# MoE expert loop: start credits for the slot and gathered-output semaphores, shifted waits on PE and ACT, and a trimmed PSUM reuse wait

A Trainium2 kernel in raw Bass, reviewed for correctness before it was run.

## The reference

~~~python
import jax, jax.numpy as jnp
from jax import lax
import numpy as np
D_MODEL = 1024
BATCH = 1
SEQ = 256
DEPTH = 2
DEC_BATCH = 8
DEC_SEQ = 8
PAST_LEN = 2048
PAGE_SIZE = 128
HEAD_DIM = 64
N_HEADS = 8
N_KV_HEADS = 2
GROUP = N_HEADS // N_KV_HEADS
ATTN_DIM = N_HEADS * HEAD_DIM
KV_DIM = N_KV_HEADS * HEAD_DIM
WINDOW = 128
ATTN_SCALE = HEAD_DIM ** -0.5
CONV_DIM = 256
CONV_WIDTH = 3
N_MEM = 256
MEM_HEADS = 4
MEM_DIM = MEM_HEADS * HEAD_DIM
N_BRANCH = 3
IN_DIM = ATTN_DIM + 2 * KV_DIM + 3 * CONV_DIM + MEM_DIM + N_BRANCH * D_MODEL
D_FF = 2816
N_EXPERTS = 8
TOP_K = 2
N_DENSE = (DEPTH + 1) // 2
N_MOE = DEPTH // 2
ALPHA = (2 * DEPTH) ** 0.25
BETA = (8 * DEPTH) ** -0.25
LN_EPS = 1e-5
kernel_name = "hybrid_swa_sink_shortconv_memxattn_moe_deepnorm_step"
def _layer_norm(x, g, b):
    xf = x.astype(jnp.float32)
    mu = jnp.mean(xf, axis=-1, keepdims=True)
    var = jnp.mean(jnp.square(xf - mu), axis=-1, keepdims=True)
    y = (xf - mu) * lax.rsqrt(var + LN_EPS) * g.astype(jnp.float32) + b.astype(jnp.float32)
    return y.astype(x.dtype)
def _split_in(z):
    sizes = (ATTN_DIM, KV_DIM, KV_DIM, CONV_DIM, CONV_DIM, CONV_DIM, MEM_DIM,
             D_MODEL, D_MODEL, D_MODEL)
    idx = np.cumsum(sizes)[:-1].tolist()
    return jnp.split(z, idx, axis=-1)
def _sink_softmax(s, sink):
    m = jnp.maximum(jnp.max(s, axis=-1, keepdims=True), sink)
    e = jnp.exp(s - m)
    return e / (jnp.sum(e, axis=-1, keepdims=True) + jnp.exp(sink - m))
def _window_attn_prompt(q, k, v, sink):
    b, s = q.shape[:2]
    nb = s // WINDOW
    qb = q.reshape(b, nb, WINDOW, N_KV_HEADS, GROUP, HEAD_DIM)
    kb = k.reshape(b, nb, WINDOW, N_KV_HEADS, HEAD_DIM)
    vb = v.reshape(b, nb, WINDOW, N_KV_HEADS, HEAD_DIM)
    def band(t):
        prev = jnp.concatenate([jnp.zeros_like(t[:, :1]), t[:, :-1]], axis=1)
        return jnp.concatenate([prev, t], axis=2)
    kband, vband = band(kb), band(vb)
    sc = jnp.einsum('bnqkgd,bnjkd->bnkgqj', qb, kband,
                    preferred_element_type=jnp.float32) * ATTN_SCALE
    qi = jnp.arange(WINDOW)[:, None]
    kj = jnp.arange(2 * WINDOW)[None, :]
    dist = qi + WINDOW - kj
    kpos = jnp.arange(nb)[:, None, None] * WINDOW + kj - WINDOW
    mask = (dist >= 0) & (dist < WINDOW) & (kpos >= 0)
    sc = jnp.where(mask[:, None, None], sc, -jnp.inf)
    p = _sink_softmax(sc, sink.astype(jnp.float32).reshape(N_KV_HEADS, GROUP, 1, 1))
    o = jnp.einsum('bnkgqj,bnjkd->bnqkgd', p.astype(v.dtype), vband)
    tail = min(WINDOW, s)
    return o.reshape(b, s, ATTN_DIM), k[:, s - tail:], v[:, s - tail:]
def _window_attn_sample(q, k, v, buf_k, buf_v, sink):
    b, t = q.shape[:2]
    nbuf = buf_k.shape[1]
    k_all = jnp.concatenate([buf_k, k], axis=1)
    v_all = jnp.concatenate([buf_v, v], axis=1)
    qg = q.reshape(b, t, N_KV_HEADS, GROUP, HEAD_DIM)
    sc = jnp.einsum('btkgd,bjkd->bkgtj', qg, k_all,
                    preferred_element_type=jnp.float32) * ATTN_SCALE
    dist = jnp.arange(t)[:, None] + nbuf - jnp.arange(nbuf + t)[None, :]
    mask = (dist >= 0) & (dist < WINDOW)
    sc = jnp.where(mask, sc, -jnp.inf)
    p = _sink_softmax(sc, sink.astype(jnp.float32).reshape(N_KV_HEADS, GROUP, 1, 1))
    o = jnp.einsum('bkgtj,bjkd->btkgd', p.astype(v.dtype), v_all)
    return o.reshape(b, t, ATTN_DIM), k_all[:, t:], v_all[:, t:]
def _short_conv(u_ext, w):
    t = u_ext.shape[1] - (CONV_WIDTH - 1)
    out = w[0] * u_ext[:, 0:t]
    for j in range(1, CONV_WIDTH):
        out = out + w[j] * u_ext[:, j:j + t]
    return out
def _mem_attn(qm, km, vm):
    sc = jnp.einsum('bshd,bmhd->bhsm', qm, km, preferred_element_type=jnp.float32) * ATTN_SCALE
    p = jax.nn.softmax(sc, axis=-1)
    o = jnp.einsum('bhsm,bmhd->bshd', p.astype(vm.dtype), vm)
    return o.reshape(qm.shape[0], qm.shape[1], MEM_DIM)
def _mixer(x, w_in, conv_w, sink, p_attn, p_conv, p_mem, w_o, mem_k, mem_v,
           buf_k, buf_v, buf_conv):
    b, t = x.shape[:2]
    q, k, v, h, g_b, g_c, qm, gate_a, gate_c, gate_m = _split_in(x @ w_in)
    q = q.reshape(b, t, N_HEADS, HEAD_DIM)
    k = k.reshape(b, t, N_KV_HEADS, HEAD_DIM)
    v = v.reshape(b, t, N_KV_HEADS, HEAD_DIM)
    if buf_k is None:
        o_a, nk, nv = _window_attn_prompt(q, k, v, sink)
        u_prev = jnp.zeros((b, CONV_WIDTH - 1, CONV_DIM), x.dtype)
    else:
        o_a, nk, nv = _window_attn_sample(q, k, v, buf_k, buf_v, sink)
        u_prev = buf_conv
    u_ext = jnp.concatenate([u_prev, g_c * h], axis=1)
    o_c = g_b * _short_conv(u_ext, conv_w)
    o_m = _mem_attn(qm.reshape(b, t, MEM_HEADS, HEAD_DIM), mem_k, mem_v)
    merged = (jax.nn.sigmoid(gate_a) * (o_a @ p_attn)
              + jax.nn.sigmoid(gate_c) * (o_c @ p_conv)
              + jax.nn.sigmoid(gate_m) * (o_m @ p_mem))
    new_conv = u_ext[:, u_ext.shape[1] - (CONV_WIDTH - 1):]
    return merged @ w_o, nk, nv, new_conv
def _swiglu(x, wg, wu, wd):
    return (jax.nn.silu(x @ wg) * (x @ wu)) @ wd
def _moe(x, w_router, b_router, wg, wu, wd):
    shp = x.shape
    xt = x.reshape(-1, D_MODEL)
    logits = jnp.dot(xt, w_router, preferred_element_type=jnp.float32) + b_router.astype(jnp.float32)
    top_v, top_i = lax.top_k(logits, TOP_K)
    top_w = jax.nn.softmax(top_v, axis=-1)
    gates = jnp.sum(jax.nn.one_hot(top_i, N_EXPERTS, dtype=jnp.float32) * top_w[..., None], axis=1)
    gates = gates.astype(x.dtype)
    y = jnp.zeros_like(xt)
    for e in range(N_EXPERTS):
        y = y + gates[:, e:e + 1] * _swiglu(xt, wg[e], wu[e], wd[e])
    return y.reshape(shp)
def _ffn(x, l, ffn_w_gate, ffn_w_up, ffn_w_down, router_w, router_b,
         exp_w_gate, exp_w_up, exp_w_down):
    i = l // 2
    if l % 2 == 0:
        return _swiglu(x, ffn_w_gate[i], ffn_w_up[i], ffn_w_down[i])
    return _moe(x, router_w[i], router_b[i], exp_w_gate[i], exp_w_up[i], exp_w_down[i])
def setup_inputs(seed: int = 0) -> dict:
    key = jax.random.key(seed)
    ks = jax.random.split(key, 32)
    f32 = jnp.float32
    def nrm(k, shape, scale):
        return jax.random.normal(k, shape, f32) * scale
    win_buf = min(WINDOW, PAST_LEN)
    return {
        "x_prompt": nrm(ks[0], (BATCH, SEQ, D_MODEL), 1.0),
        "x_sample": nrm(ks[1], (DEC_BATCH, DEC_SEQ, D_MODEL), 1.0),
        "mem_prompt": nrm(ks[2], (BATCH, N_MEM, D_MODEL), 1.0),
        "cache_win_k": nrm(ks[3], (DEPTH, DEC_BATCH, win_buf, N_KV_HEADS, HEAD_DIM), 1.0),
        "cache_win_v": nrm(ks[4], (DEPTH, DEC_BATCH, win_buf, N_KV_HEADS, HEAD_DIM), 1.0),
        "cache_conv": nrm(ks[5], (DEPTH, DEC_BATCH, CONV_WIDTH - 1, CONV_DIM), 1.0),
        "cache_mem_k": nrm(ks[6], (DEPTH, DEC_BATCH, N_MEM, MEM_HEADS, HEAD_DIM), 1.0),
        "cache_mem_v": nrm(ks[7], (DEPTH, DEC_BATCH, N_MEM, MEM_HEADS, HEAD_DIM), 1.0),
        "w_in": nrm(ks[8], (DEPTH, D_MODEL, IN_DIM), D_MODEL ** -0.5),
        "conv_w": nrm(ks[9], (DEPTH, CONV_WIDTH, CONV_DIM), CONV_WIDTH ** -0.5),
        "sink": nrm(ks[10], (DEPTH, N_HEADS), 1.0),
        "p_attn": nrm(ks[11], (DEPTH, ATTN_DIM, D_MODEL), ATTN_DIM ** -0.5),
        "p_conv": nrm(ks[12], (DEPTH, CONV_DIM, D_MODEL), CONV_DIM ** -0.5),
        "p_mem": nrm(ks[13], (DEPTH, MEM_DIM, D_MODEL), MEM_DIM ** -0.5),
        "w_o": nrm(ks[14], (DEPTH, D_MODEL, D_MODEL), BETA * D_MODEL ** -0.5),
        "w_mem_k": nrm(ks[15], (DEPTH, D_MODEL, MEM_DIM), D_MODEL ** -0.5),
        "w_mem_v": nrm(ks[16], (DEPTH, D_MODEL, MEM_DIM), D_MODEL ** -0.5),
        "ln1_g": 1.0 + nrm(ks[17], (DEPTH, D_MODEL), 0.02),
        "ln1_b": nrm(ks[18], (DEPTH, D_MODEL), 0.02),
        "ln2_g": 1.0 + nrm(ks[19], (DEPTH, D_MODEL), 0.02),
        "ln2_b": nrm(ks[20], (DEPTH, D_MODEL), 0.02),
        "ffn_w_gate": nrm(ks[21], (N_DENSE, D_MODEL, D_FF), D_MODEL ** -0.5),
        "ffn_w_up": nrm(ks[22], (N_DENSE, D_MODEL, D_FF), D_MODEL ** -0.5),
        "ffn_w_down": nrm(ks[23], (N_DENSE, D_FF, D_MODEL), BETA * D_FF ** -0.5),
        "router_w": nrm(ks[24], (N_MOE, D_MODEL, N_EXPERTS), D_MODEL ** -0.5),
        "router_b": nrm(ks[25], (N_MOE, N_EXPERTS), 0.01),
        "exp_w_gate": nrm(ks[26], (N_MOE, N_EXPERTS, D_MODEL, D_FF), D_MODEL ** -0.5),
        "exp_w_up": nrm(ks[27], (N_MOE, N_EXPERTS, D_MODEL, D_FF), D_MODEL ** -0.5),
        "exp_w_down": nrm(ks[28], (N_MOE, N_EXPERTS, D_FF, D_MODEL), BETA * D_FF ** -0.5),
    }
def reference(x_prompt, x_sample, mem_prompt, cache_win_k, cache_win_v, cache_conv,
              cache_mem_k, cache_mem_v, w_in, conv_w, sink, p_attn, p_conv, p_mem, w_o,
              w_mem_k, w_mem_v, ln1_g, ln1_b, ln2_g, ln2_b, ffn_w_gate, ffn_w_up,
              ffn_w_down, router_w, router_b, exp_w_gate, exp_w_up, exp_w_down):
    xp, xs = x_prompt, x_sample
    wk_p, wv_p, cv_p, mk_p, mv_p, wk_s, wv_s, cv_s = [], [], [], [], [], [], [], []
    b, n_mem = mem_prompt.shape[:2]
    for l in range(DEPTH):
        mk = (mem_prompt @ w_mem_k[l]).reshape(b, n_mem, MEM_HEADS, HEAD_DIM)
        mv = (mem_prompt @ w_mem_v[l]).reshape(b, n_mem, MEM_HEADS, HEAD_DIM)
        mix, nk, nv, nc = _mixer(xp, w_in[l], conv_w[l], sink[l], p_attn[l], p_conv[l],
                                 p_mem[l], w_o[l], mk, mv, None, None, None)
        xp = _layer_norm(ALPHA * xp + mix, ln1_g[l], ln1_b[l])
        xp = _layer_norm(ALPHA * xp + _ffn(xp, l, ffn_w_gate, ffn_w_up, ffn_w_down, router_w,
                                           router_b, exp_w_gate, exp_w_up, exp_w_down),
                         ln2_g[l], ln2_b[l])
        wk_p.append(nk); wv_p.append(nv); cv_p.append(nc); mk_p.append(mk); mv_p.append(mv)
        mix, nk, nv, nc = _mixer(xs, w_in[l], conv_w[l], sink[l], p_attn[l], p_conv[l],
                                 p_mem[l], w_o[l], cache_mem_k[l], cache_mem_v[l],
                                 cache_win_k[l], cache_win_v[l], cache_conv[l])
        xs = _layer_norm(ALPHA * xs + mix, ln1_g[l], ln1_b[l])
        xs = _layer_norm(ALPHA * xs + _ffn(xs, l, ffn_w_gate, ffn_w_up, ffn_w_down, router_w,
                                           router_b, exp_w_gate, exp_w_up, exp_w_down),
                         ln2_g[l], ln2_b[l])
        wk_s.append(nk); wv_s.append(nv); cv_s.append(nc)
    return (xp, xs, jnp.stack(wk_p), jnp.stack(wv_p), jnp.stack(cv_p), jnp.stack(mk_p),
            jnp.stack(mv_p), jnp.stack(wk_s), jnp.stack(wv_s), jnp.stack(cv_s))
_drawn_inputs = setup_inputs
def setup_inputs(seed=0):
    import zlib
    import numpy as np
    out = dict(_drawn_inputs(seed))
    spreads = {}
    factors = {'sink': 8.0, 'router_b': 4.855}
    for name, (base, spread) in spreads.items():
        noise = np.random.default_rng([zlib.crc32(name.encode()), seed]).standard_normal(out[name].shape)
        drawn = base * np.exp(spread * noise) if base else spread * noise
        out[name] = __import__('jax').numpy.asarray(drawn.astype(out[name].dtype))
    for name, factor in factors.items():
        out[name] = (out[name] * factor).astype(out[name].dtype)
    return out
~~~

## The kernel before

This version passed the check below.

Parts that the change does not touch are left out, as marked.

~~~python
from contextlib import ExitStack
import concourse.bass as bass
from concourse import mybir
F32 = mybir.dt.float32
F32R = mybir.dt.float32r
I32 = mybir.dt.int32
U32 = mybir.dt.uint32
ALU = mybir.AluOpType
ACT = mybir.ActivationFunctionType
AX = mybir.AxisListType.X
P = 128
D = 1024
KD = D // P
NP = 256
NB = 8
TS = 8
NS = NB * TS
T = NP + NS
HD = 64
NEG = -1.0e30
SCALE = HD ** -0.5
ALPHA = 4 ** 0.25
EPS = 1e-5
FF = 2816
NBLK = FF // 256
NE = 8
ROUNDS = 3
UNIT = 2048
RING = 6
HI_RING = 3
RING_MOE = 11
AHEAD = HI_RING - 1
FIN_BANK = (0, 1, 2, 3, 6, 7)
TILES = ((0, 128), (128, 128), (256, 64))
Z_COLS = ([0, 256, 512, 768, 1024, 1280, 1536]
# ... lines 36 to 44 left out
STREAM = ([(k, l, 0) for l in range(2) for k in ("mk", "mv")]
          + layer_units(0) + ffn_units() + layer_units(1))
N_DENSE = len(STREAM)
UNIT_OF = {u: n for n, u in enumerate(STREAM)}
EXPERT = [("g", 0), ("u", 0)]
# ... lines 50 to 52 left out
NX = len(EXPERT)
# ... lines 54 to 58 left out
LD_BASE = list(_at)
JOBS = [("smem", 0), ("pmem", 0), ("pmem", 1), ("smem", 1),
        ("pwin", (0, 0)), ("pwin", (0, 1)), ("pwin", (1, 0)), ("pwin", (1, 1)), ("swin", 0)]
NJ = len(JOBS)
SEGMENT_HEADS = (0, 2, 1, 3)
# ... lines 64 to 94 left out
SLOTS = slots(0)
EVENTS = [x[1:] for w in sorted(SLOTS) for x in SLOTS[w] if x[0] == "event"]
N_EVENTS = len(EVENTS)
EVENT_NO = {e: n for n, e in enumerate(EVENTS)}
OUTS = []
# ... lines 100 to 108 left out
OUT_NO = {o: n for n, o in enumerate(OUTS)}
# ... lines 110 to 115 left out
OUT_MIDS = _mid
MERGES = [o for o in OUTS if o[0] in ("pconv", "pmem", "pattn")]
MERGE_NO = {o: n for n, o in enumerate(MERGES)}
def build_trunk(nc, A, O):
    with ExitStack() as ctx:
# ... lines 121 to 136 left out
        def sem(name):
            return ctx.enter_context(nc.semaphore(name))
# ... lines 139 to 209 left out
        ygh = take("ygh", [P, D], F32R)
        ygl = take("ygl", [P, D], F32R)
        sil = take("sil", [P, 2, 256])
        hf = take("hf", [P, 2, 256])
# ... lines 214 to 216 left out
        slot_next = take("slot_next", [P, T], F32R)
        slot_cur = take("slot_cur", [P, T], F32R)
        gs_next = take("gs_next", [P, 1])
        gs_cur = take("gs_cur", [P, 1])
# ... lines 221 to 246 left out
        ps = ctx.enter_context(nc.psum_tensor("ps", [P, 8, 512], F32))
        ps_sc = ps[:, 4:6, :].rearrange("p b (s w) -> p (b s) w", w=256)
        ps_tr = ps[:, 6:8, :]
        MEAN, VAR = 4, 5
# ... lines 251 to 254 left out
        zeroed = sem("zeroed")
        slot_ok = sem("slot_ok")
        ld_x = sem("ld_x")
        ld_vec = sem("ld_vec")
# ... lines 259 to 319 left out
        e_silu = sem("e_silu")
        e_h = sem("e_h")
        e_tr = sem("e_tr")
        e_hi = sem("e_hi")
        e_lo = sem("e_lo")
        y_hi = sem("y_hi")
        y_lo = sem("y_lo")
        fin_tr = sem("fin_tr")
        fin_cp = sem("fin_cp")
# ... lines 329 to 362 left out
        def _(sp):
# ... lines 364 to 389 left out
            sp.wait_ge(rt_total, 1)
            total = sp.value_load(total_i[0:1, 0:1], min_val=NE, max_val=ROUNDS * NE)
            with sp.Fori(NE - 1, total) as step:
                for n in range(NX):
                    expert_unit(step, step % NE, n)
            for n in range(AHEAD):
                expert_unit(total, 0, n)
        @block.gpsimd
        def _(pool):
# ... lines 399 to 495 left out
        CONSTS = 7
        CONST_LOADS = 18 * 16
        @block.scalar
        def _(act):
# ... lines 500 to 659 left out
                        if work[0] == "pv":
                            o_copy(l, work[1])
                        elif work[0] == "event":
                            event_copy(l, work[1:])
                        else:
                            exps(l, work[1])
                    if u[0] == "pattn":
                        for f in range(4 * u[2], 4 * u[2] + 4):
                            act.wait_ge(merge_done, l * len(MERGES) + MERGE_NO[("pattn", f)] + 1)
                            act.activation(xh[:, f, :], merged[:, f, :], ACT.Copy, scale=0.5).then_inc(mh_done, 1)
            mixer(0)
            layer_norm(0, True, 0)
            for i in range(NBLK):
                for half in range(2):
                    hi(UNIT_OF[("fg" if half == 0 else "fu", 0, i)] + AHEAD)
                    if half == 0 and i >= 1:
                        act.wait_ge(ff_h, i)
                        act.activation(hTh[:, 2 * i - 2:2 * i, :], hfull[:, (i - 1) % 2, :, :], ACT.Copy).then_inc(ff_hi, 1)
                    if half == 1:
                        act.wait_ge(unit_done, UNIT_OF[("fg", 0, i)] + 1)
                        if i >= 2:
                            act.wait_ge(ff_h, i - 1)
                        act.activation(silu[:, i % 2, :, :], ps[:, 4 * (i % 2):4 * (i % 2) + 2, 0:T], ACT.Silu).then_inc(ff_silu, 1)
            act.wait_ge(ff_h, NBLK)
            act.activation(hTh[:, 2 * NBLK - 2:2 * NBLK, :], hfull[:, (NBLK - 1) % 2, :, :], ACT.Copy).then_inc(ff_hi, 1)
            for i in range(NBLK):
                hi(UNIT_OF[("fd", 0, i)] + AHEAD)
            layer_norm(1, True, 32)
            mixer(1)
            layer_norm(2, False, 8)
            def hi_moe(step, n):
                s = n % RING_MOE
                act.wait_ge(ld[s], step * (16 * (NX // RING_MOE)) + (LD_BASE[s] + 16 * (n // RING_MOE + 1)))
                act.wait_ge(unit_done, step * NX + (N_DENSE + n - HI_RING + 1))
                act.activation(high[(N_DENSE + n) % HI_RING][:, :], raw_moe[s][:, :], ACT.Copy).then_inc(hi_done, 1)
            for k in range(6):
                t0, tn = TILES[k // 2]
                act.wait_ge(xt_mm, k + 1)
                act.activation(xtokh[0:tn, k // 2, 512 * (k % 2):512 * (k % 2) + 512], ps[0:tn, 2 + k, :],
                               ACT.Copy).then_inc(xt_hi, 1)
            for t in range(3):
                act.wait_ge(rt_top, t + 1)
                tn = TILES[t][1]
                act.activation(pair[0:tn, t, 1:2], pair[0:tn, t, 0:1], ACT.Exp).then_inc(rt_exp, 1)
            for n in range(AHEAD):
                hi_moe(0, n)
            def gathered_hi(first):
                for c in range(4):
                    act.wait_ge(side_mm, first + (c + 1))
                    act.activation(xeh[:, 2 * c:2 * c + 2, :], ps[:, 6 + c % 2, 0:256].rearrange("p (f s) -> p f s", s=P),
                                   ACT.Copy).then_inc(xe_hi, 1)
            gathered_hi(0)
            act.wait_ge(rt_total, 1)
            total = act.value_load(total_i[0:1, 0:1], min_val=NE, max_val=ROUNDS * NE)
            with act.Fori(0, total) as step:
                for n, (kind, i) in enumerate(EXPERT):
                    hi_moe(step, n + AHEAD)
                    if kind == "g" and i >= 1:
                        act.wait_ge(e_tr, step * NBLK + i)
                        act.activation(heh[:, (i - 1) % 2, :, :], ps[:, 4 + (i - 1) % 2, 0:256]
                                       .rearrange("p (f s) -> p f s", s=P), ACT.Copy).then_inc(e_hi, 1)
                    if kind == "u":
                        act.wait_ge(unit_done, step * NX + (N_DENSE + n + 1))
                        act.activation(sil[:, i % 2, :], ps[:, 2 + i % 2, 0:256], ACT.Silu).then_inc(e_silu, 1)
                    if kind == "d" and i == NBLK - 2:
                        gathered_hi(step * 14 + 14)
                        act.wait_ge(e_tr, step * NBLK + NBLK)
                        act.activation(heh[:, (NBLK - 1) % 2, :, :], ps[:, 4 + (NBLK - 1) % 2, 0:256]
                                       .rearrange("p (f s) -> p f s", s=P), ACT.Copy).then_inc(e_hi, 1)
                    if kind == "d" and i == NBLK - 1:
                        act.wait_ge(unit_done, step * NX + (N_DENSE + NX))
                        act.wait_ge(slot_ok, step + 1)
                        act.activation(ygh[:, :], ps[:, 0:2, :].rearrange("p b n -> p (b n)"), ACT.Copy,
                                       scale=gs_cur[:, 0:1]).then_inc(y_hi, 1)
            layer_norm(3, False, 40)
        @block.vector
        def _(dve):
            links = [0]
            def link(ins):
                links[0] += 1
                ins.then_inc(chain, 1)
                dve.wait_ge(chain, links[0])
            def lo(n):
                if n >= N_DENSE:
                    return
                dve.wait_ge(hi_done, n + 1)
                dve.tensor_tensor(low[n % RING][:, :], raw[n % RING][:, :],
                                  high[n % HI_RING][:, :].bitcast(F32), ALU.subtract).then_inc(lo_done, 1)
            dve.wait_ge(const, CONSTS)
            link(dve.tensor_scalar(row_i[:, 1:2], row_i[:, 0:1], 7, None, ALU.bitwise_and))
            link(dve.tensor_scalar(row_i[:, 2:3], row_i[:, 0:1], 5, None, ALU.logical_shift_right))
            link(dve.tensor_copy(row_f[:, 0:2], row_i[:, 1:3]))
            link(dve.tensor_copy(iota_f[:, :], iota_i[:, :]))
            for bg in range(2):
                first, last_key = row_f[:, 2:3], row_f[:, 3:4]
                link(dve.tensor_scalar(mask_dec[:, bg, 0:128], iota_f[:, :], row_f[:, 0:1], NEG, ALU.is_le, ALU.mult))
                link(dve.tensor_scalar(first, row_f[:, 1:2], 8.0, 32.0 * bg, ALU.mult, ALU.add))
                link(dve.tensor_tensor(last_key, first, row_f[:, 0:1], ALU.add))
                link(dve.tensor_scalar(mask_dec[:, bg, 128:192], iota_f[:, 0:64], first, NEG, ALU.is_lt, ALU.mult))
                link(dve.tensor_scalar(small[:, 0:64], iota_f[:, 0:64], last_key, NEG, ALU.is_gt, ALU.mult))
                link(dve.tensor_tensor(mask_dec[:, bg, 128:192], mask_dec[:, bg, 128:192], small[:, 0:64], ALU.add))
            dve.wait_ge(ld_const, CONST_LOADS)
            link(dve.tensor_scalar(sink_p[:, :, :], sink_p[:, :, :], -1.0, None, ALU.mult))
            link(dve.tensor_scalar(sink_s[:, :, :], sink_s[:, :, :], -1.0, None, ALU.mult))
            for k in range(10):
                dve.wait_ge(start_tr, k + 1)
                t, f = (k // 2, 4 * (k % 2)) if k < 6 else ((k - 6) // 2, 4 * (k % 2))
                t0, tn = TILES[t]
                src = ps[:, k % 8, :].rearrange("p (f t) -> p f t", t=P)[:, :, 0:tn]
                high_part, low_part = (xh, xl) if k < 6 else (mTh, mTl)
                dve.wait_ge(start_hi, k + 1)
                if k < 6:
                    dve.tensor_copy(x[:, f:f + 4, t0:t0 + tn], src)
                dve.tensor_tensor(low_part[:, f:f + 4, t0:t0 + tn], src,
                                  high_part[:, f:f + 4, t0:t0 + tn].bitcast(F32), ALU.subtract).then_inc(start_lo, 1)
            for n in range(AHEAD):
                lo(n)
            dve.wait_ge(start_tr, 11)
            dve.tensor_copy(vecs[:, :], ps[:, 2, 0:76]).then_inc(vconst, 1)
            for n in range(4):
                lo(n + AHEAD)
                l, is_v = n // 2, n % 2
                dve.wait_ge(unit_done, n + 1)
                dve.tensor_copy((mv if is_v else mtok)[:, l, :, :],
                                ps[:, 3 if n % 2 == 0 else 6, :].rearrange("p (t c) -> p t c", c=256)).then_inc(mem_cp, 1)
            def scores(l, j):
                kind, idx = JOBS[j]
                n, w = job_shape(kind, idx)
                dve.wait_ge(sc_mm, l * NJ + j + 1)
                if l * NJ + j >= 1:
                    e = ("probs", (j - 1) % NJ, 0)
                    dve.wait_ge(tr_mm, (l if j else l - 1) * N_EVENTS + EVENT_NO[e] + 1)
                nmax, shift = small[:, 8:8 + n], small[:, 12:12 + n]
                if kind in ("smem", "pmem"):
                    link(dve.tensor_scalar(sc[:, 0:n, 0:w], ps_sc[:, 0:n, 0:w], SCALE, None, ALU.mult))
                    link(dve.tensor_reduce(small[:, 0:n], sc[:, 0:n, 0:w], AX, ALU.max))
                    dve.tensor_scalar(nmax, small[:, 0:n], -1.0, None, ALU.mult).then_inc(sc_cp, 1)
                    return
                if kind == "pwin":
                    mask = mask_win[:, 256 - w:256].unsqueeze(1).to_broadcast([P, n, w])
                    nsink = sink_p[:, l, 4 * idx[1]:4 * idx[1] + 4]
                    link(dve.scalar_tensor_tensor(sc[:, 0:n, 0:w], ps_sc[:, 0:n, 0:w], SCALE, mask, ALU.mult, ALU.add))
                else:
# ... lines 803 to 894 left out
                    dve.tensor_tensor(x[:, f, :], x[:, f, :], ps[:, MEAN, 0:T], ALU.subtract).then_inc(centered, 1)
                dve.wait_ge(std_done, L + 1)
                dve.reciprocal(std[:, :], std[:, :]).then_inc(rstd_done, 1)
                dve.wait_ge(rstd_done, L + 1)
                for f in range(KD):
                    dve.tensor_tensor(x[:, f, :], x[:, f, :], std[:, :], ALU.mult).then_inc(normed, 1)
                if split:
                    for f in range(KD):
                        dve.wait_ge(x_done, KD * L + f + 1)
                        dve.tensor_tensor(xl[:, f, :], x[:, f, :], xh[:, f, :].bitcast(F32), ALU.subtract).then_inc(xl_done, 1)
            def mixer(l):
                for i, u in enumerate(layer_units(l)):
                    lo(UNIT_OF[u] + AHEAD)
                    if u == ("z", l, 6):
                        conv(l)
                    if u == ("z", l, 8):
                        dve.wait_ge(och_done, l + 1)
                        dve.tensor_tensor(ocl[:, :, :], hbc[:, 4:6, :], och[:, :, :].bitcast(F32), ALU.subtract).then_inc(ocl_done, 1)
                        dve.wait_ge(ocl_done, l + 1)
                    if u == ("z", l, 6):
                        last_rows(l)
                    if u[0] in ("pconv", "pmem"):
                        for f in range(KD):
                            merge(l, u[0], f)
                    for work in SLOTS.get(i, ()):
                        if work[0] == "pv":
                            o_low(l, work[1])
                        elif work[0] == "scores":
                            scores(l, work[1])
                            normalise(l, work[1])
                    if u[0] == "pattn":
                        for f in range(4 * u[2], 4 * u[2] + 4):
                            merge(l, "pattn", f)
                            dve.wait_ge(mh_done, KD * l + f + 1)
                            dve.scalar_tensor_tensor(xl[:, f, :], merged[:, f, :], 0.5, xh[:, f, :].bitcast(F32),
                                                     ALU.mult, ALU.subtract).then_inc(ml_done, 1)
                    if u[0] == "wo":
                        residual(l, 2 * u[2])
                        residual(l, 2 * u[2] + 1)
            mixer(0)
            layer_norm(0, True)
            def ffn_low(i):
                dve.wait_ge(ff_hi, i + 1)
                dve.tensor_tensor(hTl[:, 2 * i:2 * i + 2, :], hfull[:, i % 2, :, :],
                                  hTh[:, 2 * i:2 * i + 2, :].bitcast(F32), ALU.subtract).then_inc(ff_lo, 1)
            for i in range(NBLK):
                lo(UNIT_OF[("fg", 0, i)] + AHEAD)
                if i >= 1:
                    ffn_low(i - 1)
                lo(UNIT_OF[("fu", 0, i)] + AHEAD)
                dve.wait_ge(ff_silu, i + 1)
                dve.wait_ge(unit_done, UNIT_OF[("fu", 0, i)] + 1)
                if i >= 2:
                    dve.wait_ge(ff_lo, i - 1)
                dve.tensor_tensor(hfull[:, i % 2, :, :], silu[:, i % 2, :, :],
                                  ps[:, 4 * (i % 2) + 2:4 * (i % 2) + 4, 0:T], ALU.mult).then_inc(ff_h, 1)
            ffn_low(NBLK - 1)
            for i in range(NBLK):
                lo(UNIT_OF[("fd", 0, i)] + AHEAD)
            for k, f in enumerate((4, 5, 6, 7, 0, 1, 2, 3)):
                if k < KD - 1:
                    dve.wait_ge(down_mm, k + 1)
                else:
                    dve.wait_ge(unit_done, UNIT_OF[("fd", 0, NBLK - 1)] + 1)
                dve.scalar_tensor_tensor(x[:, f, :], x[:, f, :], ALPHA, ps[:, f, 0:T], ALU.mult, ALU.add).then_inc(resid, 1)
            layer_norm(1, True)
            mixer(1)
            layer_norm(2, False)
            dve.wait_ge(x_done, KD * 3)
            dve.memset(pos[:, :, :], 1.0e6)
            dve.memset(gates[:, :, :], 0.0)
            link(dve.memset(slot_cur[:, :].bitcast(F32), 0.0))
            link(dve.memset(ygh[:, :].bitcast(F32), 0.0))
            link(dve.memset(ygl[:, :].bitcast(F32), 0.0))
            for k in range(6):
                t0, tn = TILES[k // 2]
                dve.wait_ge(xt_hi, k + 1)
                cols = slice(512 * (k % 2), 512 * (k % 2) + 512)
                dve.tensor_tensor(xtokl[0:tn, k // 2, cols], ps[0:tn, 2 + k, :],
                                  xtokh[0:tn, k // 2, cols].bitcast(F32), ALU.subtract).then_inc(xt_lo, 1)
            dve.wait_ge(ld_const, CONST_LOADS + 32)
            dve.wait_ge(rt_mm, 1)
            for t, (t0, tn) in enumerate(TILES):
                r = slice(0, tn)
                link(dve.tensor_tensor(logit[r, t, :], ps[r, 0, 8 * t:8 * t + 8], rb[r, :], ALU.add))
                link(dve.max(top[r, t, :], logit[r, t, :]))
                link(dve.max_index(topi[r, t, :], top[r, t, :], logit[r, t, :]))
                dve.tensor_tensor(pair[r, t, 0:1], top[r, t, 1:2], top[r, t, 0:1], ALU.subtract).then_inc(rt_top, 1)
                link(dve.tensor_copy(topf[r, t, :], topi[r, t, :]))
                link(dve.tensor_scalar(oh1[r, t, :], iota_f[r, 0:8], topf[r, t, 0:1], None, ALU.is_equal))
                link(dve.tensor_scalar(oh2[r, t, :], iota_f[r, 0:8], topf[r, t, 1:2], None, ALU.is_equal))
                dve.tensor_tensor(chosen[r, t, :], oh1[r, t, :], oh2[r, t, :], ALU.add).then_inc(rt_sel, 1)
            for t, (t0, tn) in enumerate(TILES):
                r = slice(0, tn)
                dve.wait_ge(rt_exp, t + 1)
                link(dve.tensor_scalar(pair[r, t, 2:3], pair[r, t, 1:2], 1.0, None, ALU.add))
                link(dve.reciprocal(pair[r, t, 2:3], pair[r, t, 2:3]))
                link(dve.tensor_tensor(pair[r, t, 3:4], pair[r, t, 1:2], pair[r, t, 2:3], ALU.mult))
                link(dve.tensor_scalar(oh1[r, t, :], oh1[r, t, :], pair[r, t, 2:3], None, ALU.mult))
                link(dve.tensor_scalar(oh2[r, t, :], oh2[r, t, :], pair[r, t, 3:4], None, ALU.mult))
                for k in range(ROUNDS):
                    link(dve.tensor_tensor(gates[r, t, NE * k:NE * k + NE], oh1[r, t, :], oh2[r, t, :], ALU.add))
            dve.wait_ge(rt_rank, 1)
            for t, (t0, tn) in enumerate(TILES):
                r = slice(0, tn)
                link(dve.scalar_tensor_tensor(posm[r, t, :], chosen[r, t, :], -65536.0, ps[r, 1, 8 * t:8 * t + 8],
                                              ALU.mult, ALU.add))
                for k in range(ROUNDS):
                    link(dve.tensor_scalar(pos[r, t, NE * k:NE * k + NE], posm[r, t, :], 65536.0 - 128.0 * k, None, ALU.add))
            link(dve.tensor_reduce(cnt[:, 0:1], ps[:, 1, 24:32], AX, ALU.max))
            link(dve.tensor_scalar(cnt[:, 1:2], cnt[:, 0:1], 128.0, float(NE), ALU.is_gt, ALU.mult))
            link(dve.tensor_scalar(cnt[:, 2:3], cnt[:, 0:1], 256.0, float(NE), ALU.is_gt, ALU.mult))
            link(dve.tensor_tensor(cnt[:, 3:4], cnt[:, 1:2], cnt[:, 2:3], ALU.add))
            link(dve.tensor_scalar(cnt[:, 3:4], cnt[:, 3:4], float(NE), None, ALU.add))
            dve.tensor_copy(total_i[:, :], cnt[:, 3:4]).then_inc(rt_total, 1)
            link(dve.tensor_scalar(x[:, :, :], x[:, :, :], ALPHA, None, ALU.mult))
            def lo_moe(step, n):
                dve.wait_ge(hi_done, step * NX + (N_DENSE + n + 1))
                s = n % RING_MOE
                dve.tensor_tensor(low_moe[s][:, :], raw_moe[s][:, :],
                                  high[(N_DENSE + n) % HI_RING][:, :].bitcast(F32), ALU.subtract).then_inc(lo_done, 1)
            def one_hot(step):
                for t, (t0, tn) in enumerate(TILES):
                    dve.tensor_scalar(onehot[0:tn, t, :], iota_f[0:tn, :], pos[0:tn, t, bass.ds(step, 1)], None, ALU.is_equal)
                dve.tensor_copy(gcol[:, :].unsqueeze(2), gates[:, :, bass.ds(step, 1)]).then_inc(oh_done, 1)
            def gathered_lo(first, round_hi):
                for c in range(4):
                    dve.wait_ge(xe_hi, round_hi + (c + 1))
                    dve.tensor_copy(xel[:, 2 * c:2 * c + 2, :], ps[:, 6 + c % 2, 256:512].rearrange("p (f s) -> p f s", s=P)
                                    ).then_inc(side_cp, 1)
                dve.wait_ge(side_mm, first + 5)
                dve.tensor_copy(slot_next[:, :], ps[:, 6, 0:T]).then_inc(side_cp, 1)
                dve.wait_ge(side_mm, first + 6)
                dve.tensor_copy(gs_next[:, :], ps[:, 7, 0:1]).then_inc(side_cp, 1)
            def add_back(first):
                for f in range(KD):
                    dve.wait_ge(side_mm, first + (f + 1))
                    dve.tensor_tensor(x[:, f, :], x[:, f, :], ps[:, 6 + f % 2, 0:T], ALU.add).then_inc(side_cp, 1)
            one_hot(0)
            for n in range(AHEAD):
                lo_moe(0, n)
            gathered_lo(0, 0)
            dve.wait_ge(rt_total, 1)
            total = dve.value_load(total_i[0:1, 0:1], min_val=NE, max_val=ROUNDS * NE)
            links_before, links[0] = links[0], 0
            with dve.Fori(0, total) as step:
                for n, (kind, i) in enumerate(EXPERT):
                    lo_moe(step, n + AHEAD)
# ... lines 1043 to 1046 left out
                    if kind == "u":
                        dve.wait_ge(e_silu, step * NBLK + (i + 1))
                        dve.tensor_tensor(hf[:, i % 2, :], sil[:, i % 2, :], ps[:, 2 + i % 2, 256:512], ALU.mult).then_inc(e_h, 1)
                        if i == 0:
                            add_back(step * 14 + 6)
                            dve.tensor_copy(slot_cur[:, :], slot_next[:, :])
                            dve.tensor_copy(gs_cur[:, :], gs_next[:, :]).then_inc(slot_ok, 1)
                        if i == NBLK // 2:
                            one_hot(step + 1)
# ... lines 1056 to 1061 left out
                    if kind == "d" and i == NBLK - 1:
                        dve.wait_ge(y_hi, step + 1)
                        dve.scalar_tensor_tensor(ygl[:, :], ps[:, 0:2, :].rearrange("p b n -> p (b n)"), gs_cur[:, 0:1],
                                                 ygh[:, :].bitcast(F32), ALU.mult, ALU.subtract).then_inc(y_lo, 1)
            assert links[0] == 0
            links[0] = links_before
            add_back(total * 14 + 6)
            layer_norm(3, False)
            for k in range(6):
# ... lines 1071 to 1075 left out
        def _(pe):
# ... lines 1077 to 1292 left out
            DOWN = (4, 5, 6, 7, 0, 1, 2, 3)
# ... lines 1294 to 1324 left out
            layer_norm(1, None, DOWN)
            mixer(1)
            layer_norm(2, None, range(KD))
            pe.wait_ge(x_done, KD * 3)
            pe.wait_ge(ld_const, CONST_LOADS + 32)
            for t, (t0, tn) in enumerate(TILES):
                for k in range(KD):
                    last = pe.matmul(ps[0:tn, 0, 8 * t:8 * t + 8], x[:, k, t0:t0 + tn], rw[:, k, :],
                                     start=k == 0, stop=k == KD - 1)
            last.then_inc(rt_mm, 1)
            for k in range(6):
                t0, tn = TILES[k // 2]
                for f in range(4):
                    last = pe.transpose(ps[0:tn, 2 + k, 128 * f:128 * f + 128], x[:, 4 * (k % 2) + f, t0:t0 + tn], ident[:, :])
                last.then_inc(xt_mm, 1)
            pe.wait_ge(rt_sel, 3)
            pe.wait_ge(const, CONSTS + 1)
            for t, (t0, tn) in enumerate(TILES):
                for m in range(t):
                    pe.matmul(ps[0:tn, 1, 8 * t:8 * t + 8], ones[:, 0:tn], chosen[:, m, :], start=m == 0, stop=False)
                pe.matmul(ps[0:tn, 1, 8 * t:8 * t + 8], before[0:tn, 0:tn], chosen[0:tn, t, :], start=t == 0, stop=True)
            for t, (t0, tn) in enumerate(TILES):
                last = pe.matmul(ps[:, 1, 24:32], ones[0:tn, :], chosen[0:tn, t, :], start=t == 0, stop=t == 2)
            last.then_inc(rt_rank, 1)
            def gather(first, round_no):
                pe.wait_ge(oh_done, round_no)
                for c in range(4):
                    if not (type(first) is int and first + c < 2):
                        pe.wait_ge(side_cp, first + (c - 1))
                    for part, tok in enumerate((xtokh, xtokl)):
                        for f in range(2):
                            out = ps[:, 6 + c % 2, 256 * part + 128 * f:256 * part + 128 * f + 128]
                            for t, (t0, tn) in enumerate(TILES):
                                cols = slice(128 * (2 * c + f), 128 * (2 * c + f) + 128)
                                last = pe.matmul(out, tok[0:tn, t, cols], onehot[0:tn, t, :], start=t == 0, stop=t == 2)
                    last.then_inc(side_mm, 1)
                pe.wait_ge(side_cp, first + 3)
                for t, (t0, tn) in enumerate(TILES):
                    last = pe.transpose(ps[:, 6, t0:t0 + tn], onehot[0:tn, t, :].bitcast(F32), ident[0:tn, 0:tn])
                last.then_inc(side_mm, 1)
                pe.wait_ge(side_cp, first + 4)
                for t, (t0, tn) in enumerate(TILES):
                    last = pe.matmul(ps[:, 7, 0:1], onehot[0:tn, t, :].bitcast(F32), gcol[0:tn, t:t + 1], start=t == 0, stop=t == 2)
                last.then_inc(side_mm, 1)
            def scatter(first):
                for f in range(KD):
                    pe.wait_ge(side_cp, first + (f - 1))
                    cols = slice(128 * f, 128 * f + 128)
                    out = ps[:, 6 + f % 2, 0:T]
                    pe.matmul(out, ygh[:, cols], slot_cur[:, :], start=True, stop=False)
                    pe.matmul(out, ygl[:, cols], slot_cur[:, :], start=False, stop=True).then_inc(side_mm, 1)
            pe.wait_ge(xt_lo, 6)
            gather(0, 1)
            pe.wait_ge(rt_total, 1)
            total = pe.value_load(total_i[0:1, 0:1], min_val=NE, max_val=ROUNDS * NE)
            pe.wait_ge(side_cp, 6)
            with pe.Fori(0, total) as step:
                def block_transposed(i):
                    pe.wait_ge(e_h, step * NBLK + (i + 1))
                    for f in range(2):
                        last = pe.transpose(ps[:, 4 + i % 2, 128 * f:128 * f + 128], hf[:, i % 2, 128 * f:128 * f + 128], ident[:, :])
                    last.then_inc(e_tr, 1)
                for n, (kind, i) in enumerate(EXPERT):
                    pe.wait_ge(lo_done, step * NX + (N_DENSE + n + 1))
                    wh, wl = high[(N_DENSE + n) % HI_RING], low_moe[n % RING_MOE]
                    if kind == "d":
                        if i == NBLK - 1:
                            gather(step * 14 + 14, step + 2)
                            block_transposed(i)
                        pe.wait_ge(e_lo, step * NBLK + (i + 1))
                        if i == 0:
                            pe.wait_ge(y_lo, step)
                        for k in range(2):
                            for half in range(2):
                                c = slice(D * k + 512 * half, D * k + 512 * half + 512)
                                out = ps[:, half, :]
                                pe.matmul(out, heh[:, i % 2, k, :], wh[:, c], start=i == 0 and k == 0, stop=False)
                                pe.matmul(out, heh[:, i % 2, k, :], wl[:, c], start=False, stop=False)
                                last = pe.matmul(out, hel[:, i % 2, k, :], wh[:, c], start=False,
                                                 stop=i == NBLK - 1 and k == 1)
                        last.then_inc(unit_done, 1)
                        continue
                    if kind == "g":
                        if i == 0:
                            pe.wait_ge(side_cp, step * 14 + 6)
                        if i >= 2:
                            pe.wait_ge(e_h, step * NBLK + (i - 1))
                        else:
                            pe.wait_ge(e_h, step * NBLK)
                    half = 0 if kind == "g" else 1
                    out = ps[:, 2 + i % 2, 256 * half:256 * half + 256]
                    for k in range(KD):
                        c = slice(256 * k, 256 * k + 256)
                        pe.matmul(out, xeh[:, k, :], wh[:, c], start=k == 0, stop=False)
                        pe.matmul(out, xeh[:, k, :], wl[:, c], start=False, stop=False)
                        last = pe.matmul(out, xel[:, k, :], wh[:, c], start=False, stop=k == KD - 1)
                    last.then_inc(unit_done, 1)
                    if kind == "g" and i >= 1:
                        block_transposed(i - 1)
                    if (kind, i) == ("u", 0):
                        pe.wait_ge(slot_ok, step)
                        pe.wait_ge(y_lo, step)
                        scatter(step * 14 + 6)
            pe.wait_ge(slot_ok, total)
            pe.wait_ge(y_lo, total)
            scatter(total * 14 + 6)
            pe.wait_ge(side_cp, total * 14 + 14)
            layer_norm(3, 1, range(KD))
            for k in range(6):
                t0, tn = TILES[k // 2]
                if k == 0:
                    pe.wait_ge(x_done, KD * 4)
                for f in range(4):
                    last = pe.transpose(ps[0:tn, FIN_BANK[k], 128 * f:128 * f + 128],
                                        x[:, 4 * (k % 2) + f, t0:t0 + tn], ident[:, :])
                last.then_inc(fin_tr, 1)
_INS = ["x_prompt", "x_sample", "mem_prompt", "cache_win_k", "cache_win_v", "cache_conv", "cache_mem_k",
        "cache_mem_v", "w_in", "conv_w", "sink", "p_attn", "p_conv", "p_mem", "w_o", "w_mem_k", "w_mem_v",
        "ln1_g", "ln1_b", "ln2_g", "ln2_b", "ffn_w_gate", "ffn_w_up", "ffn_w_down", "router_w", "router_b",
        "exp_w_gate", "exp_w_up", "exp_w_down"]
_OUTS = [("y_prompt", (1, 256, 1024)), ("y_sample", (8, 8, 1024)),
         ("win_k_prompt", (2, 1, 128, 2, 64)), ("win_v_prompt", (2, 1, 128, 2, 64)),
         ("conv_prompt", (2, 1, 2, 256)),
         ("mem_k_prompt", (2, 1, 256, 4, 64)), ("mem_v_prompt", (2, 1, 256, 4, 64)),
         ("win_k_sample", (2, 8, 128, 2, 64)), ("win_v_sample", (2, 8, 128, 2, 64)),
         ("conv_sample", (2, 8, 2, 256))]
def kernel(**inputs):
    import numpy as _np
    import concourse.bacc as _bacc
    from concourse import mybir as _mybir
    from concourse.bass_utils import run_bass_kernel_spmd as _run
    nc = _bacc.Bacc("TRN2", target_bir_lowering=False, num_devices=1)
    arrays, A, O = {}, {}, {}
    for name in _INS:
        a = _np.ascontiguousarray(inputs[name])
        arrays[f"in_{name}_dram"] = a
        A[name] = nc.dram_tensor(f"in_{name}_dram", a.shape, _mybir.dt.from_np(a.dtype), kind="ExternalInput").ap()
    for name, shape in _OUTS:
        O[name] = nc.dram_tensor(f"out_{name}_dram", shape, _mybir.dt.float32, kind="ExternalOutput").ap()
    build_trunk(nc, A, O)
    r = _run(nc, [arrays], core_ids=[0])
    return tuple(r.results[0][f"out_{name}_dram"] for name, _ in _OUTS)
~~~

## The change

The zero fills of `slot_cur` and `ygl` now post `slot_ok` and `y_lo` themselves, so the first scatter of the expert loop waits directly on the buffers it reads. Every later wait on these two semaphores moves up by one to account for the starting count. The change also drops the vector engine's own chain waits after those two fills. It removes the PE wait on `e_h` at the first two gate blocks of a round, because the last block of the previous round already waits for the same count.

~~~diff
--- before.py
+++ after.py
@@ -727,9 +727,9 @@
                         act.activation(heh[:, (NBLK - 1) % 2, :, :], ps[:, 4 + (NBLK - 1) % 2, 0:256]
                                        .rearrange("p (f s) -> p f s", s=P), ACT.Copy).then_inc(e_hi, 1)
                     if kind == "d" and i == NBLK - 1:
                         act.wait_ge(unit_done, step * NX + (N_DENSE + NX))
-                        act.wait_ge(slot_ok, step + 1)
+                        act.wait_ge(slot_ok, step + 2)
                         act.activation(ygh[:, :], ps[:, 0:2, :].rearrange("p b n -> p (b n)"), ACT.Copy,
                                        scale=gs_cur[:, 0:1]).then_inc(y_hi, 1)
             layer_norm(3, False, 40)
         @block.vector
@@ -962,11 +962,11 @@
             layer_norm(2, False)
             dve.wait_ge(x_done, KD * 3)
             dve.memset(pos[:, :, :], 1.0e6)
             dve.memset(gates[:, :, :], 0.0)
-            link(dve.memset(slot_cur[:, :].bitcast(F32), 0.0))
+            dve.memset(slot_cur[:, :].bitcast(F32), 0.0).then_inc(slot_ok, 1)
             link(dve.memset(ygh[:, :].bitcast(F32), 0.0))
-            link(dve.memset(ygl[:, :].bitcast(F32), 0.0))
+            dve.memset(ygl[:, :].bitcast(F32), 0.0).then_inc(y_lo, 1)
             for k in range(6):
                 t0, tn = TILES[k // 2]
                 dve.wait_ge(xt_hi, k + 1)
                 cols = slice(512 * (k % 2), 512 * (k % 2) + 512)
@@ -1392,9 +1392,9 @@
                             gather(step * 14 + 14, step + 2)
                             block_transposed(i)
                         pe.wait_ge(e_lo, step * NBLK + (i + 1))
                         if i == 0:
-                            pe.wait_ge(y_lo, step)
+                            pe.wait_ge(y_lo, step + 1)
                         for k in range(2):
                             for half in range(2):
                                 c = slice(D * k + 512 * half, D * k + 512 * half + 512)
                                 out = ps[:, half, :]
@@ -1408,10 +1408,8 @@
                         if i == 0:
                             pe.wait_ge(side_cp, step * 14 + 6)
                         if i >= 2:
                             pe.wait_ge(e_h, step * NBLK + (i - 1))
-                        else:
-                            pe.wait_ge(e_h, step * NBLK)
                     half = 0 if kind == "g" else 1
                     out = ps[:, 2 + i % 2, 256 * half:256 * half + 256]
                     for k in range(KD):
                         c = slice(256 * k, 256 * k + 256)
@@ -1421,13 +1419,13 @@
                     last.then_inc(unit_done, 1)
                     if kind == "g" and i >= 1:
                         block_transposed(i - 1)
                     if (kind, i) == ("u", 0):
-                        pe.wait_ge(slot_ok, step)
-                        pe.wait_ge(y_lo, step)
+                        pe.wait_ge(slot_ok, step + 1)
+                        pe.wait_ge(y_lo, step + 1)
                         scatter(step * 14 + 6)
-            pe.wait_ge(slot_ok, total)
-            pe.wait_ge(y_lo, total)
+            pe.wait_ge(slot_ok, total + 1)
+            pe.wait_ge(y_lo, total + 1)
             scatter(total * 14 + 6)
             pe.wait_ge(side_cp, total * 14 + 14)
             layer_norm(3, 1, range(KD))
             for k in range(6):
~~~

## The check

The check is the build for the chip, then a run in the instruction-level simulator with its race detector on. The run must end, and the outputs must be finite and agree with the reference within bounds. The ways it can end:

A. it passes
B. a data race: two accesses to the same memory (SBUF, PSUM or DRAM) that nothing orders, a PSUM bank conflict among them
C. a semaphore race: a wait that different increments can meet, or an increment or clear that is not ordered with a wait and can change what the wait sees
D. deadlock or hang: instructions wait on each other for ever, whether the build finds the cycle, the simulator stops, or the run times out
E. NaN or inf turns up in an output or on the way
F. wrong values: finite, but they differ from the reference by more than the check allows
G. a read of memory that was never written or still holds another tile's data, or an access out of bounds
H. the build refuses the kernel: no space, an operand or instruction that the hardware rules do not allow, or a check of the builder such as low-precision accumulation
I. the chip stops the program with an error

## The review, before the run

The riskiest part is the pair of shifted counters, followed by the dropped `e_h` wait and then the dropped `link` calls.

**`slot_ok`.** Only DVE increments it: once from `dve.memset(slot_cur...)`, then once per trip from the `gs_cur` copy at `u` 0. After the copy of trip s it holds s+2.
- ACT's `act.wait_ge(slot_ok, step + 2)` is met by that trip's own copy, the same event as before. At step 0 it needs 2, from the memset and the first copy.
- PE's `pe.wait_ge(slot_ok, step + 1)` before `scatter` needs the copy of trip s-1, or the memset at step 0.
- DVE copies in trip s only after `add_back`, which needs that scatter. The scatter needs only trip s-1's copy, so no cycle forms.
- After the loop the count is total+1, which matches `total + 1`.

**`y_lo`.** Only DVE increments it: the `ygl` memset, then once at the end of each trip. On entry to trip s it can reach s+1.
- PE waits for `step + 1` at `u` 0 and at `d` 0, so the previous trip's `ygl` write has ended, including its read of banks 0 and 1.
- At step 0 the memset alone satisfies both waits.
- After the loop, `total + 1` is exact.

All increments of each semaphore come from one in-order engine. A given count therefore always means the same instruction, and two different increments cannot satisfy one wait. No shown wait on either name keeps the old numbering. The hidden DVE loop lines fall around the `hel` and `gathered_lo` work.

**Dropped links.**
- The `slot_cur` memset is followed on DVE by the still-linked `ygh` memset, whose chain wait covers it along with `pos` and `gates`.
- The `ygl` memset has no DVE chain wait directly behind it. The next DVE write of `ygl` comes after `y_hi`, and that trip's `add_back` has already waited for a scatter that itself waited on `y_lo`.
- PE reads `ygl` after `y_lo` ≥ 1. It reads `ygh` after the same wait, since the `ygh` memset was chained before the `ygl` memset.
- ACT's first write of `ygh` follows `slot_ok` ≥ 2, later in DVE order than the memset and after the scatter that read the zeros.
- `links` is counted at build time, so fewer links keep the chain values consistent. `assert links[0] == 0` still concerns the loop body only.

**Removed `pe.wait_ge(e_h, step * NBLK)`.** NBLK is 11. Gate block 0 writes bank 2, last read for block 10 of the previous trip. Block 1 writes bank 3, last read for block 9.
- DVE's product reads those banks and posts `e_h`; ACT's Silu read precedes that product.
- In `d` with i = 10, PE calls `block_transposed(10)`, which waits `e_h` ≥ 11·(s-1)+11 = 11·s. That is the removed value, reached earlier in PE's own stream.
- At step 0 the removed wait was for 0. Banks 2 and 3 last held the token transposes, and `pe.wait_ge(xt_lo, 6)` covers their readers.
- Blocks from 2 upward keep their wait.

**Banks 0 and 1 at step 0.** They held router logits and ranks. DVE reads them before posting `rt_total`, and PE waits for that before the loop.

**Other checks.**
- `gs_cur` and `slot_cur` are overwritten only after the scatter that used the old slot, and after ACT and DVE used the old gate scale.
- `hf` reuse is ordered through `e_silu`, `unit_done` and PE program order.
- The expressions `step + 1`, `step + 2` and `total + 1` have the same form as existing waits.
- Shapes, dtypes, initial fills and arithmetic are unchanged. `ygh`, `ygl` and `slot_cur` are still zeroed before the first scatter, so no unwritten memory enters the products.

The place that deserves the least trust is the reuse of banks 2 and 3 across the loop edge, which now depends on a wait one trip back. That wait is unconditional and in the same queue, so the ordering holds.

Chances: A 93%, B 2.5%, C 1.5%, D 1.5%, E 0.2%, F 0.5%, G 0.3%, H 0.4%, I 0.1%.

Forecast: A

## The result

The version passed the check.

## Which parts matter

Each of these was run through the same check:

- the change without its part at lines 731 to 731 (from `act.wait_ge(slot_ok, step + 1)`) of the kernel before: passed the check
- the change without its part at lines 966 to 968 (from `link(dve.memset(slot_cur[:, :].bitcast(F32), 0.0))`) of the kernel before: deadlocked ("DeadlockException: Deadlock detected! / simulate(): machine quiescent with 7 timeline(s) still parked — deadlock: /   core 0 I-10566: parked on SemWait { wait: SyncWait { sync_type: semaphore, id: 113, ant_name: Some("unit_done"), wait_mode: sem_ge_reg, wait_value: None, wait_reg: Some("SP_tmp_436") }, receive_overhead_ns: 0 }")
- the change without its part at lines 1425 to 1429 (from `pe.wait_ge(slot_ok, step)`) of the kernel before: failed with a data race ("RaceCondition: Single-core race (core 0) / READ(ygh_125) without proper synchronization with prior op WRITE(ygh_125) which is Activation instruction #537, but this READ is only synchronized with Activation instructions through #536. / Prior Instruction I-2274 : ACT Activation wait:S[slot_ok]>=R[Activation_tmp_2271] out=[dt.float32r@ygh_125_set:[[1024, 128], [1, 1024]]] in=[dt.float32@ps_set:[[4096, 128], [1, 1024]], 0, dt.float32@gs_cur_135_set:[[1, 128], [1, 1]], 0] func=ActivationFunctionType.Copy  update:S[y_hi]++1")

## Why

The change adds one starting count to `slot_ok` and to `y_lo`, and moves the waits up to match. The full version passed, and two of the three partial versions failed, so the credits and the PE scatter waits form one matched set.

**The credits.** `dve.memset(slot_cur...)` and `dve.memset(ygl...)` each post one increment before the loop. One run kept the shifted waits and left the credits out. It deadlocked, and code order shows why:
- PE: `gather(0, 1)` posts six `side_mm` counts before the loop. In trip 0, at `("u", 0)` PE reaches `pe.wait_ge(slot_ok, step + 1)`, which needs 1, and only after it `scatter(step * 14 + 6)`.
- DVE, trip 0: at `u` with `i == 0` it runs `add_back(step * 14 + 6)`, whose first wait needs `side_mm` to reach 7. Only after that does the `gs_cur` copy post `slot_ok`.

PE therefore waits for a DVE increment that stands behind a scatter PE has not issued. The one printed parked wait is on `unit_done`, with a register named `SP_tmp_436`. That looks like a later victim, not the pair itself. The two memset credits break the cycle: the `y_lo` wait beside it also needs 1 at trip 0.

**The PE waits before the scatter.** At trip s the scatter reads the `ygh` and `ygl` written at the end of trip s-1. Counting the credit, that end brings `y_lo` to s+1. `pe.wait_ge(y_lo, step + 1)` asks for exactly that, and `total + 1` does so after the loop.

The run with the old `step` and `total` waits raced: a read of `ygh` was ordered only through Activation instruction #536, while the `ygh` write was #537. This fits the count. With the credit present, a wait for s is already met without the `y_lo` of trip s-1. That `y_lo` follows DVE's `dve.wait_ge(y_hi, step + 1)`, so it is what carries ACT's `ygh` write to PE. The later wait at `d` 0 cannot help, because it stands after the scatter.

**ACT's wait on `slot_ok`.** `step + 2` names this trip's own `gs_cur` copy. The version that kept `step + 1`, one short, still passed. Other waits account for it. DVE's products for blocks 1 and up follow the copy in its stream and post `e_h`. PE's `block_transposed` waits on `e_h` up to block 10 before the last `d` unit. ACT then waits for `step * NX + (N_DENSE + NX)` on `unit_done`. The shift keeps the wait's meaning, but the other waits already give the order.

**The removed `e_h` wait.** For gate blocks 0 and 1 it asked for 11·s, with NBLK = 11. In trip s-1 PE ran `block_transposed(i)` at i = 10, which waits for 11·(s-1) + 11, the same value, earlier in the same queue. In trip 0 it asked for nothing. `pe.wait_ge(xt_lo, 6)` covers the earlier readers of banks 2 and 3. Restoring this wait alone was not run.

**The dropped `link` calls.** The next write of `ygl` follows `y_hi`. That depends on PE work behind a `y_lo` wait, so the memset has ended.

**What is not settled.** The credits were removed only together, and the four PE waits were reverted only together. The race text names `ygh`, so it speaks for `y_lo`. By the code, the `e_h` waits also order PE's read of `slot_cur`, so the PE `slot_ok` shift alone may not matter (not run). The `d` 0 shift was not run either; the same count is already waited for at `u` 0. The message does not say which trip the raced read belongs to.

## On a chip

The simulator's pass shows no fault under its own ordering model; no chip run is shown, so the result there is not run. The reuse of PSUM banks 2 and 3 across the loop edge now rests on semaphore waits one trip back, and the Trainium skill's page "PSUM — Partial Sum Buffer" says the chip raises an error, and does not stall, when two engines meet in one bank and quadrant.

## The review in hindsight

The forecast was right. The deciding step was to count both semaphores with their starting credit and match each wait to one event: "On entry to trip s it can reach s+1" and "PE waits for `step + 1` at `u` 0 and at `d` 0". The two failing partial runs agree with that arithmetic, one from each side.

"The scatter needs only trip s-1's copy, so no cycle forms" is the argument that fails when the credit is missing, as the deadlocked run shows.

One thing was left unsaid. For ACT's `slot_ok` wait the review showed that `step + 2` names the same event as before, but not that the event is already implied by `unit_done` and the `e_h` chain. The run that kept `step + 1` passed, so the higher count on this wait is not what holds `gs_cur` in order. That is an omission, not an error in the forecast.

The place it trusted least, banks 2 and 3 after the removed `e_h` wait, was argued from `block_transposed(10)` at the same count. No partial run isolates it.

## What to carry to other kernels

When a semaphore gains a starting credit, list every wait on it and check that each still names the same event: here a credit without its shifted PE scatter waits gave a race, and shifted waits without the credits gave a deadlock. A wait one count short can still pass when another chain orders the same accesses, so a pass with a short wait does not prove the short number right. Before accepting a removed wait, look for an earlier wait on the same semaphore in the same queue that asks for at least the same count, and check that every path passes through it.
